# A change to a kernel

A Trainium2 kernel in Tile for eight cores. Each change is traced through the code before it is run; then its result is given, and at the end why.

## The inputs

From the reference program:

~~~python
D_MODEL = 1024
BATCH = 1
SEQ = 512
DEPTH = 1
CHUNK = 128
MLP_GROUPS = 8
MLP_GROUP_DIM = 128
MLP_WIDTH = MLP_GROUPS * MLP_GROUP_DIM
WINDOW = 128
N_Q_HEADS = 16
N_KV_HEADS = 2
HEAD_DIM = 64
Q_PER_KV = N_Q_HEADS // N_KV_HEADS
ATTN_WIDTH = N_Q_HEADS * HEAD_DIM
KV_WIDTH = N_KV_HEADS * HEAD_DIM
N_BRANCHES = 2
SPLITS = (2 * MLP_WIDTH,
          2 * MLP_WIDTH + ATTN_WIDTH,
          2 * MLP_WIDTH + ATTN_WIDTH + KV_WIDTH,
          2 * MLP_WIDTH + ATTN_WIDTH + 2 * KV_WIDTH)
IN_COLS = 2 * MLP_WIDTH + ATTN_WIDTH + 2 * KV_WIDTH + N_BRANCHES * D_MODEL
PEER_HEADS = 8
PEER_NKEYS = 128
PEER_EXPERTS = PEER_NKEYS * PEER_NKEYS
PEER_TOPK = 16
PEER_QDIM = 256
PEER_HALF = PEER_QDIM // 2
PEER_BLOCK = 128
ALPHA = (2.0 * DEPTH) ** 0.25
BETA = (8.0 * DEPTH) ** -0.25
LN_EPS = 1e-5
N_MOD = 6
kernel_name = 'hybrid_gmlp_swa_peer_block'
_drawn_inputs = setup_float32
def setup_float32(seed: int = 0) -> dict:
    key = jax.random.key(0)
    ks = jax.random.split(key, 24)
    nrm = lambda k, shape, s: jax.random.normal(k, shape, jnp.float32) * s
    L, D = DEPTH, D_MODEL
    return {
        'x': nrm(ks[0], (BATCH, SEQ, D), 1.0),
        'c': nrm(ks[1], (BATCH, D), 1.0),
        'w_ada': nrm(ks[2], (L, D, N_MOD * D), 0.1 * D ** -0.5),
        'b_ada': nrm(ks[3], (L, N_MOD * D), 0.02),
        'w_in': nrm(ks[4], (L, D, IN_COLS), D ** -0.5),
        'lnv_g': 1.0 + nrm(ks[5], (L, MLP_WIDTH), 0.02),
        'lnv_b': nrm(ks[6], (L, MLP_WIDTH), 0.02),
        'w_spatial': nrm(ks[7], (L, MLP_GROUPS, CHUNK, CHUNK), CHUNK ** -0.5),
        'b_spatial': 1.0 + nrm(ks[8], (L, MLP_GROUPS, CHUNK), 0.1),
        'attn_sinks': nrm(ks[9], (L, N_Q_HEADS), 0.5),
        'w_proj_a': nrm(ks[10], (L, MLP_WIDTH, D), BETA * MLP_WIDTH ** -0.5),
        'w_proj_b': nrm(ks[11], (L, ATTN_WIDTH, D), BETA * ATTN_WIDTH ** -0.5),
        'w_out': nrm(ks[12], (L, D, D), BETA * D ** -0.5),
        'ln1_g': 1.0 + nrm(ks[13], (L, D), 0.02),
        'ln1_b': nrm(ks[14], (L, D), 0.02),
        'w_pq': nrm(ks[15], (L, D, PEER_HEADS * PEER_QDIM), D ** -0.5),
        'sub_keys1': nrm(ks[16], (L, PEER_HEADS, PEER_NKEYS, PEER_HALF), PEER_HALF ** -0.5),
        'sub_keys2': nrm(ks[17], (L, PEER_HEADS, PEER_NKEYS, PEER_HALF), PEER_HALF ** -0.5),
        'peer_u': nrm(ks[18], (L, PEER_EXPERTS, D), D ** -0.5),
        'peer_v': nrm(ks[19], (L, PEER_EXPERTS, D), BETA * PEER_HEADS ** -0.5),
        'ln2_g': 1.0 + nrm(ks[20], (L, D), 0.02),
        'ln2_b': nrm(ks[21], (L, D), 0.02),
    }
def setup_float32(seed=0):
    import zlib
    import numpy as np
    out = dict(_drawn_inputs(seed))
    spreads = {}
    factors = {'b_ada': 3.206,
     'lnv_g': 33.676,
     'lnv_b': 32.658,
     'b_spatial': 4.131,
     'attn_sinks': 152.515,
     'ln2_g': 25.683,
     'ln2_b': 23.953,
     'w_proj_b': 3.41}
    for name, (base, spread) in spreads.items():
        noise = np.random.default_rng([zlib.crc32(name.encode()), seed]).standard_normal(out[name].shape)
        drawn = base * np.exp(spread * noise) if base else spread * noise
        out[name] = __import__('jax').numpy.asarray(drawn.astype(out[name].dtype))
    for name, factor in factors.items():
        out[name] = (out[name] * factor).astype(out[name].dtype)
    return out
def setup_inputs():
    return {k: jnp.asarray(v).astype(jnp.bfloat16) for k, v in setup_float32(0).items()}
~~~

## The kernel

This version passes the check below.

~~~python
from concourse import mybir
import concourse.bass as bass
BF = mybir.dt.bfloat16
F32 = mybir.dt.float32
I32 = mybir.dt.int32
ALU = mybir.AluOpType
ACT = mybir.ActivationFunctionType
AX = mybir.AxisListType
ET = mybir.EngineType
ALPHA = 2.0 ** 0.25
EPS = 1e-5
NPE = 4
CORES = ("core_a", "core_b", "hbm")
GROUPS = [list(range(8))]
def input_shard_spec():
    return {
        "peer_u": (None, CORES, None),
        "peer_v": (None, CORES, None),
        "w_pq": (None, None, CORES),
        "w_proj_a": (None, None, CORES),
        "w_proj_b": (None, None, CORES),
        "w_out": (None, CORES, None),
        "sub_keys1": (None, CORES, None, None),
        "sub_keys2": (None, CORES, None, None),
        "w_spatial": (None, CORES, None, None),
        "b_spatial": (None, CORES, None),
        "lnv_g": (None, CORES),
        "lnv_b": (None, CORES),
        "attn_sinks": (None, CORES),
    }
def kernel(tc, ins, outs):
    with tc.tile_pool(name="keep", bufs=1) as keep, \
            tc.tile_pool(name="ps", bufs=6, space=bass.MemoryType.PSUM) as psp, \
            tc.manual_schedule(engines={ET.PE, ET.DVE, ET.Activation, ET.Pool, ET.SP}):
        _body(tc, ins, outs[0], keep, psp)
def _body(tc, ins, out, keep, psp):
    nc = tc.nc
    V, A, P, T, S = nc.vector, nc.scalar, nc.gpsimd, nc.tensor, nc.sync
    pid = nc.sync.partition_id()
    def kt(shape, dt, name):
        return keep.tile(shape, dt, name=name)
    work_cm = tc.tile_pool(name="work", bufs=2)
    work = work_cm.__enter__()
    p1_cm = tc.tile_pool(name="p1", bufs=1)
    p1 = p1_cm.__enter__()
    def kp(shape, dt, name, tag=None):
        return p1.tile(shape, dt, name=name, tag=tag or name)
    def wt(shape, dt, name, bufs=2):
        return work.tile(shape, dt, name=name, bufs=bufs)
    def bank(name="b"):
        return psp.tile([128, 512], F32, name=name, tag="b")
    def vbank(name="v"):
        return psp.tile([128, 512], F32, name=name, tag="v", bufs=2)
    def bankb(name="b"):
        return psp.tile([128, 1024], BF, name=name, tag="b")
    bulk = []
    def ld(dst, src, depth=3, after=None):
        i = S.dma_start(out=dst, in_=src)
        deps = [after] if after is not None else []
        if len(bulk) >= depth:
            deps.append(bulk[-depth])
        for x in deps:
            tc.add_manual_dep(i.ins, x.ins.name,
                              mybir.DependencyInfo(mybir.DependencyClass.Sync, mybir.DependencyReason.DATA),
                              reason="few loads in flight")
        bulk.append(i)
    h2x = [kt([128, 8, w], BF, f"h2x{h}") for h, w in enumerate((128, 128, 256))]
    mod1e = kt([128, 8, 2], F32, "mod1e")
    mod2e = kt([128, 8, 4], F32, "mod2e")
    vste = kt([128, 8, 8], F32, "vste")
    aR = kt([128, 8, 512], BF, "aR")
    oR = [kt([128, 8, 128], BF, f"oR{n}") for n in range(4)]
    Mr = [kt([128, 1024], BF, f"Mr{n}") for n in range(4)]
    Lr = [kt([16, 3, 8, 16], BF, f"Lr{q}") for q in range(4)]
    Gd = [kt([128, 8, 256], BF, f"Gd{q}") for q in range(4)]
    Pr = [kt([128, 1024], BF, f"Pr{q}") for q in range(3)]
    Pr3 = [kt([128, w], BF, f"Pr3{h}") for h, w in enumerate((512, 384, 128))]
    Yr = [kt([128, 1024], BF, f"Yr{q}") for q in range(4)]
    w_in = ins["w_in"][0].rearrange("(k p) n -> p k n", p=128)
    w_ada = ins["w_ada"][0].rearrange("(k p) n -> p k n", p=128)
    crow = kp([8, 128], BF, "crow")
    A.dma_start(out=crow[:], in_=ins["c"][0].rearrange("(k p) -> k p", p=128))
    ada1 = kp([128, 8, 256], BF, "ada1", "t4")
    S.dma_start(out=ada1[:], in_=w_ada[:, :, bass.ds(pid * 256, 256)])
    brow1 = kp([1, 256], BF, "brow1")
    S.dma_start(out=brow1[:], in_=ins["b_ada"][:, bass.ds(pid * 256, 256)])
    xn = kp([128, 4, 1024], BF, "xn", "t8")
    xr = ins["x"][0].rearrange("(n p) d -> p n d", p=128)
    for n in range(4):
        S.dma_start(out=xn[:, n, :], in_=xr[:, n, :])
    win = kp([128, 8, 768], BF, "win")
    wv, wu, wq, wkv = (win[:, :, i * 128:(i + 1) * 128] for i in range(4))
    wg = [win[:, :, 512:640], win[:, :, 640:768]]
    hot = kp([128, 512], BF, "hot")
    V.memset(hot[:], 0.0)
    ident = kt([128, 128], BF, "ident")
    P.memset(ident[:], 1.0)
    P.affine_select(out=ident[:], in_=ident[:], pattern=[[-1, 128]], compare_op=ALU.is_equal, fill=0.0, base=0,
                    channel_multiplier=1)
    one = kt([1, 128], BF, "one")
    P.memset(one[:], 1.0)
    gate = kt([1, 16], BF, "gate")
    cc_cm = tc.collective(replica_groups=GROUPS, sems=34, shared_outs=[
        t[:] for t in h2x + [mod1e, mod2e, vste, aR] + oR + Mr + Lr + Gd + Pr + Pr3 + Yr])
    cc = cc_cm.__enter__()
    sems = iter(cc.sems)
    ngate = [0]
    def xchg(dst, src, gated=False, **kw):
        sem = next(sems)
        cc.remote_dma_broadcast_einops(dst, src, remote_sem=sem, **kw)
        cc.wait_inc(sem, 16, acquire=[dst])
        if gated:
            ngate[0] += 1
            return P.memset(gate[0:1, ngate[0]:ngate[0] + 1], 0.0)
    def warm(n):
        b = bank()
        for _ in range(n):
            T.matmul(b[:], lhsT=hot[:, 0:128], rhs=hot[:], start=True, stop=True)
    dmy = kp([1, 8], F32, "dmy")
    A.activation(dmy[0:1, 0:1], hot[0:1, 0:1], ACT.Gelu)
    warm(7)
    th = wt([8, 128], F32, "th")
    A.activation(th[:], crow[:], ACT.Tanh, scale=0.5)
    cs2 = wt([8, 128], F32, "cs2")
    V.scalar_tensor_tensor(out=cs2[:], in0=th[:], scalar=1.0, in1=crow[:], op0=ALU.add, op1=ALU.mult)
    csr = wt([8, 128], BF, "csr")
    V.tensor_scalar(out=csr[:], in0=cs2[:], scalar1=0.5, scalar2=None, op0=ALU.mult)
    b = bankb()
    T.transpose(b[:, 0:8], csr[:], ident[0:8, 0:8])
    cs = kp([128, 8], BF, "cs")
    V.tensor_copy(out=cs[:], in_=b[:, 0:8])
    warm(1)
    def pair(j):
        return slice((j // 2) * 256 + j % 2, (j // 2 + 1) * 256, 2)
    def modcols(ada, brow, n, dst, cols):
        b = bank()
        for j in range(n):
            for k in range(8):
                T.matmul(b[:, j:j + 1], lhsT=ada[:, k, cols(j)], rhs=cs[:, k:k + 1], start=(k == 0), stop=False)
            T.matmul(b[:, j:j + 1], lhsT=brow[0:1, cols(j)], rhs=one[0:1, 0:1], start=False, stop=True)
        V.tensor_copy(out=dst, in_=b[:, 0:n])
    m1 = kp([128, 2], F32, "m1")
    modcols(ada1, brow1, 2, m1[:], lambda j: slice(j * 128, (j + 1) * 128))
    g1 = xchg(mod1e[:], m1[:], True, repeat="R p f -> S p R f")
    kvo = (pid // 4) * 64
    ld(wv, w_in[:, :, bass.ds(pid * 128 + 1024, 128)], 8, g1)
    ld(wu, w_in[:, :, bass.ds(pid * 128, 128)], 8)
    wsn = kp([128, 128], BF, "wsn")
    S.dma_start(out=wsn[:], in_=ins["w_spatial"][0, 0])
    bsr = kp([1, 128], BF, "bsr")
    S.dma_start(out=bsr[:], in_=ins["b_spatial"][0])
    ld(wq, w_in[:, :, bass.ds(pid * 128 + 2048, 128)], 8)
    ld(wkv[:, :, 0:64], w_in[:, :, bass.ds(kvo + 3072, 64)], 8)
    ld(wkv[:, :, 64:128], w_in[:, :, bass.ds(kvo + 3200, 64)], 8)
    snk = kp([128, 2], BF, "snk")
    S.dma_start(out=snk[:], in_=ins["attn_sinks"][0:1, :].to_broadcast([128, 2]))
    lvg = kp([128, 1], BF, "lvg")
    S.dma_start(out=lvg[:], in_=ins["lnv_g"][0].unsqueeze(1), allow_slow_non_contiguous=True)
    lvb = kp([128, 128], BF, "lvb")
    S.dma_start(out=lvb[:], in_=ins["lnv_b"][0:1, :].to_broadcast([128, 128]))
    pu = ins["peer_u"][0].rearrange("(i p) d -> p i d", p=128)
    uTs = kt([128, 17, 1024], BF, "uTs")
    pud = ins["peer_u"][0].rearrange("(i g e) (c f) -> i c e g f", i=16, g=4, c=4)
    def ldu(lo, hi, after=None, depth=3):
        for i in range(lo, hi):
            if i < NPE:
                ld(uTs[:, i], pu[:, i, :], depth, after if i == lo else None)
            else:
                for c in range(4):
                    ld(uTs[c * 32:(c + 1) * 32, i + 1].rearrange("p (g f) -> p g f", g=4), pud[i, c], 12 if c else 9,
                       after if i == lo and c == 0 else None)
    ldu(0, 2)
    xo = kp([128, 1024], BF, "xo")
    z = [kt([128, 256], BF, f"z{h}") for h in range(2)]
    qz = kp([128, 2, 512], BF, "qz")
    P.memset(qz[64:128], 0.0)
    maskb = kt([128, 256], BF, "maskb")
    P.memset(maskb[:], 0.0)
    P.affine_select(out=maskb[:], in_=maskb[:], pattern=[[-1, 256]], compare_op=ALU.is_ge, fill=-1e30, base=128,
                    channel_multiplier=1)
    P.affine_select(out=maskb[:], in_=maskb[:], pattern=[[1, 256]], compare_op=ALU.is_ge, fill=-1e30, base=-1,
                    channel_multiplier=-1)
    P.memset(xo[64:128, :], 0.0)
    mhalf = kt([128, 8], F32, "mhalf")
    P.memset(mhalf[:], -0.5)
    iot = kt([128, 128, 16], BF, "iot")
    ioi = kt([128, 256], I32, "ioi")
    sel = kt([128, 16], BF, "sel")
    selq = kt([128, 2, 32], BF, "selq")
    with nc.allow_low_precision("0/1 values"):
        V.tensor_reduce(out=sel[:], in_=ident[:].rearrange("p (r q) -> p q r", r=8), axis=AX.X, op=ALU.add)
    V.memset(selq[:], 0.0)
    for n in range(2):
        V.tensor_copy(out=selq[:, n, n * 16:(n + 1) * 16], in_=sel[:])
    sc1p = kp([128, 8], F32, "sc1p")
    sh1 = mod1e[:, 0:4, :].rearrange("p r j -> p (r j)")
    hT = kp([128, 8, 512], BF, "hT")
    V.tensor_scalar(out=sc1p[:].rearrange("p (r j) -> p r j", j=2), in0=mod1e[:, 4:8, :], scalar1=1.0,
                    scalar2=None, op0=ALU.add)
    for h in range(2):
        tb = [bankb(), bankb(), bankb()]
        place = [(0, 0), (0, 1), (0, 2), (0, 3), (1, 0), (2, 0), (2, 1), (2, 2)]
        for n in (2 * h, 2 * h + 1):
            for k in range(8):
                e, o = place[k]
                T.transpose(tb[e][:, o * 256 + (n % 2) * 128:o * 256 + (n % 2 + 1) * 128],
                            xn[:, n, k * 128:(k + 1) * 128], ident[:])
        for k in (0, 5, 1, 2, 6, 3, 7, 4):
            e, o = place[k]
            src = tb[e][:, o * 256:(o + 1) * 256]
            dst = hT[:, k, h * 256:(h + 1) * 256]
            if k < 5:
                V.tensor_scalar(out=dst, in0=src, scalar1=sc1p[:, k:k + 1], scalar2=sh1[:, k:k + 1],
                                op0=ALU.mult, op1=ALU.add)
            else:
                A.activation(dst, src, ACT.Identity, bias=sh1[:, k:k + 1], scale=sc1p[:, k:k + 1])
    wsm = kp([128, 128], BF, "wsm")
    P.affine_select(out=wsm[:], in_=wsn[:], pattern=[[-1, 128]], compare_op=ALU.is_ge, fill=0.0, base=0,
                    channel_multiplier=1)
    vg = kp([128, 4, 128], F32, "vg")
    vst = kp([128, 4, 2], F32, "vst")
    for n in range(4):
        b = bank()
        for k in range(8):
            T.matmul(b[:, 0:128], lhsT=hT[:, k, n * 128:(n + 1) * 128], rhs=wv[:, k, :], start=(k == 0), stop=(k == 7))
        A.activation(vg[:, n], b[:, 0:128], ACT.Gelu)
        bs6 = wt([128, 6], F32, "bs6")
        V.bn_stats(out=bs6[:], in_=vg[:, n])
        V.bn_aggr(out=vst[:, n], in_=bs6[:])
    gv = xchg(vste[:], vst[:].rearrange("p n s -> p (n s)"), True, repeat="R p f -> S p R f")
    ld(wg[0], w_in[:, :, bass.ds(pid * 128 + 3328, 128)], 3, gv)
    ld(wg[1], w_in[:, :, bass.ds(pid * 128 + 4352, 128)])
    brow2 = kp([1, 512], BF, "brow2")
    S.dma_start(out=brow2[:], in_=ins["b_ada"][:, bass.ds(pid * 512 + 2048, 512)])
    ada2 = kp([128, 8, 512], BF, "ada2", "t8")
    ld(ada2[:, 0:4], w_ada[:, 0:4, bass.ds(pid * 512 + 2048, 512)])
    ld(ada2[:, 4:8], w_ada[:, 4:8, bass.ds(pid * 512 + 2048, 512)])
    wpa = kp([128, 8, 128], BF, "wpa")
    wpb = kp([128, 8, 128], BF, "wpb")
    wor = kp([128, 1024], BF, "wor")
    wpq = kt([128, 8, 256], BF, "wpq")
    skT = kt([128, 2, 128], BF, "skT")
    skn = kp([128, 2, 128], BF, "skn")
    l1r = kt([128, 2, 256], BF, "l1r")
    for j, n1 in enumerate(("ln1_g", "ln1_b")):
        for c in range(4):
            S.dma_start(out=l1r[c * 32:(c + 1) * 32, j],
                        in_=ins[n1][0:1, c * 256:(c + 1) * 256].to_broadcast([32, 256]))
    ldu(2, 4)
    wpr = ins["w_pq"][0].rearrange("(c b p j) n -> c p b (j n)", c=4, b=4, j=2)
    def ldrest(after):
        ld(wpa[:], ins["w_proj_a"][0].rearrange("(k p) n -> p k n", p=128), 3, after)
        ld(wor[:], ins["w_out"][0])
        ld(wpb[:], ins["w_proj_b"][0].rearrange("(k p) n -> p k n", p=128))
    def ldrest2(after):
        ld(wpq[0:32].rearrange("p (b j) n -> p b (j n)", j=2), wpr[0], 6, after)
        for c in range(1, 4):
            ld(wpq[c * 32:(c + 1) * 32].rearrange("p (b j) n -> p b (j n)", j=2), wpr[c], 6)
        S.dma_start(out=skn[:, 0], in_=ins["sub_keys1"][0, 0])
        S.dma_start(out=skn[:, 1], in_=ins["sub_keys2"][0, 0])
        xov = ins["x"][0].rearrange("(n s) d -> n s d", n=4)
        for n in range(4):
            S.dma_start(out=xo[n * 16:(n + 1) * 16, :], in_=xov[n, bass.ds(pid * 16, 16), :])
    def projT(w):
        b = bank()
        for k in range(8):
            T.matmul(b[:], lhsT=w[:, k, :], rhs=hT[:, k, :], start=(k == 0), stop=(k == 7))
        return b
    uT = kp([128, 512], BF, "uT")
    b = projT(wu)
    A.activation(uT[:], b[:], ACT.Gelu)
    A.activation(dmy[0:1, 1:2], hot[0:1, 0:1], ACT.Exp)
    q32 = wt([128, 32], F32, "q32", 1)
    V.tensor_reduce(out=q32[:], in_=ident[:].rearrange("p (c t) -> p t c", c=4), axis=AX.X, op=ALU.add)
    avg4 = kt([128, 128], F32, "avg4")
    V.tensor_scalar(out=avg4[:].rearrange("p (c t) -> p c t", c=4), in0=q32[:].unsqueeze(1).broadcast_to([128, 4, 32]),
                    scalar1=0.25, scalar2=None, op0=ALU.mult)
    avg8 = kt([128, 128], F32, "avg8")
    V.tensor_scalar(out=avg8[:].rearrange("p (c t) -> p c t", c=8), in0=sel[:].unsqueeze(1).broadcast_to([128, 8, 16]),
                    scalar1=0.125, scalar2=None, op0=ALU.mult)
    onef = kt([1, 128], F32, "onef")
    V.memset(onef[:], 1.0)
    epsc = kt([128, 1], F32, "epsc")
    V.memset(epsc[:], EPS / ALPHA ** 2)
    epsr = kt([1, 2], F32, "epsr")
    V.memset(epsr[0:1, 0:1], 0.0)
    V.memset(epsr[0:1, 1:2], EPS / ALPHA ** 2)
    regr = kt([128, 2, 2, 128], BF, "regr")
    V.memset(regr[:], 0.0)
    for m in range(2):
        for e in range(2):
            V.tensor_copy(out=regr[:, m, e].rearrange("p (c x t) -> p c x t", c=4, x=2)[:, :, e],
                          in_=ident[:].rearrange("p (c x t) -> p c x t", c=4, x=2)[:, :, m])
    tw = bankb()
    T.transpose(tw[:, 0:128], wsm[:], ident[:])
    wsT = kp([128, 128], BF, "wsT")
    V.tensor_copy(out=wsT[:], in_=tw[:, 0:128])
    b = projT(wq)
    vv4 = vste[:].rearrange("p r (n s) -> p r n s", s=2)
    sq = wt([128, 8, 4], F32, "sq")
    V.tensor_tensor(out=sq[:], in0=vv4[:, :, :, 0], in1=vv4[:, :, :, 0], op=ALU.mult)
    mean = wt([128, 4], F32, "mean")
    V.tensor_reduce(out=mean[:], in_=vv4[:, :, :, 0].rearrange("p r n -> p n r"), axis=AX.X, op=ALU.add)
    V.tensor_tensor(out=sq[:], in0=sq[:], in1=vv4[:, :, :, 1], op=ALU.add)
    V.tensor_scalar(out=mean[:], in0=mean[:], scalar1=0.125, scalar2=None, op0=ALU.mult)
    ex2 = wt([128, 4], F32, "ex2")
    V.tensor_reduce(out=ex2[:], in_=sq[:].rearrange("p r n -> p n r"), axis=AX.X, op=ALU.add)
    msq = wt([128, 4], F32, "msq")
    V.tensor_tensor(out=msq[:], in0=mean[:], in1=mean[:], op=ALU.mult)
    var = wt([128, 4], F32, "var")
    V.scalar_tensor_tensor(out=var[:], in0=ex2[:], scalar=0.125, in1=msq[:], op0=ALU.mult, op1=ALU.subtract)
    V.tensor_scalar(out=var[:], in0=var[:], scalar1=EPS, scalar2=EPS, op0=ALU.add, op1=ALU.max)
    rst = wt([128, 4], F32, "rst")
    P.tensor_tensor(out=rst[:], in0=var[:], in1=mhalf[:, 0:4], op=ALU.pow)
    nsnk = kp([128, 2], F32, "nsnk")
    V.tensor_scalar(out=nsnk[:], in0=snk[:], scalar1=-1.0, scalar2=None, op0=ALU.mult)
    lvgf = kp([128, 1], F32, "lvgf")
    V.tensor_copy(out=lvgf[:], in_=lvg[:])
    V.tensor_scalar(out=qz[0:64, 0], in0=b[0:64, :], scalar1=0.125, scalar2=None, op0=ALU.mult)
    A.activation(qz[0:64, 1], b[64:128, :], ACT.Copy, scale=0.125)
    kT = kp([128, 512], BF, "kT")
    xp = bank()
    T.matmul(xp[:, 0:128], lhsT=lvb[:], rhs=wsT[:], start=True, stop=False)
    T.matmul(xp[:, 0:128], lhsT=one[0:1, :], rhs=bsr[0:1, :], start=False, stop=True)
    xb = kp([128, 128], F32, "xb")
    A.copy(out=xb[:], in_=xp[:, 0:128])
    b = projT(wkv)
    A.copy(out=kT[:], in_=b[:])
    vn = kp([128, 4, 128], BF, "vn")
    mx = bank()
    for n in range(4):
        V.tensor_scalar(out=vn[:, n], in0=vg[:, n], scalar1=mean[:, n:n + 1], scalar2=rst[:, n:n + 1],
                        op0=ALU.subtract, op1=ALU.mult)
        T.matmul(mx[:, n * 128:(n + 1) * 128], lhsT=vn[:, n], rhs=wsT[:], start=True, stop=True)
    am = wt([128, 512], BF, "am", 1)
    V.scalar_tensor_tensor(out=am[:].rearrange("p (n t) -> p n t", n=4), in0=mx[:].rearrange("p (n t) -> p n t", n=4),
                           scalar=lvgf[:, 0:1], in1=xb[:].unsqueeze(1).broadcast_to([128, 4, 128]), op0=ALU.mult,
                           op1=ALU.add)
    aT = kp([128, 512], BF, "aT")
    V.tensor_tensor(out=aT[:], in0=am[:], in1=uT[:], op=ALU.mult)
    ga = xchg(aR[:], aT[:], True, repeat="R p f -> S p R f")
    ldrest(ga)
    P.iota(iot[:], [[1, 128], [0, 16]], base=0, channel_multiplier=0, allow_small_or_imprecise_dtypes=True)
    P.iota(ioi[:], [[0, 2], [1, 128]], base=0, channel_multiplier=0)
    gb = [vbank("gb0"), vbank("gb1")]
    def gateproj(j, lo, hi):
        for k in range(lo, hi):
            T.matmul(gb[j][:], lhsT=wg[j][:, k, :], rhs=hT[:, k, :], start=(k == 0), stop=(k == 7))
    gateproj(0, 0, 2)
    sm = kp([128, 4, 2], F32, "sm")
    nm = kp([128, 4, 2], F32, "nm")
    es = kp([128, 4, 2], F32, "es")
    rs = kp([128, 4, 2], F32, "rs")
    prs = [kp([128, 2, 256], BF, f"pr{n}") for n in range(4)]
    kbs = [1, 0, 0, 0]
    scs = []
    for n in range(4):
        kb = kbs[n]
        nk = 2 - kb
        b = bank()
        sc = b[:].rearrange("p (h y) -> p h y", h=2)[:, :, 0:nk * 128]
        for h in range(2):
            T.matmul(sc[:, h], lhsT=ident[:], rhs=maskb[:, kb * 128:256], start=True, stop=False)
            T.matmul(sc[:, h], lhsT=qz[:, h, n * 128:(n + 1) * 128],
                     rhs=kT[:, (n - 1 + kb) * 128:(n + 1) * 128], start=False, stop=True)
        scs.append(sc)
    def softmax(n):
        nk = 2 - kbs[n]
        mxs = wt([128, 2], F32, "mxs")
        V.tensor_reduce(out=mxs[:], in_=scs[n], axis=AX.X, op=ALU.max)
        V.scalar_tensor_tensor(out=nm[:, n], in0=mxs[:], scalar=-1.0, in1=nsnk[:], op0=ALU.mult, op1=ALU.min)
        for h in range(2):
            A.activation(prs[n][:, h, 0:nk * 128], scs[n][:, h], ACT.Exp, bias=nm[:, n, h:h + 1],
                         accum_out=sm[:, n, h:h + 1])
        if n % 2:
            g = slice(n - 1, n + 1)
            sd = wt([128, 2, 2], F32, "sd")
            V.tensor_tensor(out=sd[:], in0=nm[:, g], in1=snk[:].unsqueeze(1).broadcast_to([128, 2, 2]), op=ALU.add)
            A.activation(es[:, g], sd[:], ACT.Exp)
    def scaled(g):
        V.tensor_tensor(out=sm[:, g], in0=sm[:, g], in1=es[:, g], op=ALU.add)
        V.reciprocal(out=rs[:, g], in_=sm[:, g])
        for n in range(g.start, g.stop):
            nk = 2 - kbs[n]
            for h in range(2):
                V.tensor_scalar(out=prs[n][:, h, 0:nk * 128], in0=prs[n][:, h, 0:nk * 128], scalar1=rs[:, n, h:h + 1],
                                scalar2=None, op0=ALU.mult)
    os = kp([128, 512], BF, "os")
    pTs = {}
    def ptrans(n):
        nk = 2 - kbs[n]
        b = bankb()
        for h in range(2):
            for y in range(nk):
                T.transpose(b[:, (h * nk + y) * 128:(h * nk + y + 1) * 128], prs[n][:, h, y * 128:(y + 1) * 128],
                            ident[:])
        pTs[n] = wt([128, 512], BF, "pT", 4)
        if n % 2:
            V.tensor_copy(out=pTs[n][:, 0:nk * 256], in_=b[:, 0:nk * 256])
        else:
            A.copy(out=pTs[n][:, 0:nk * 256], in_=b[:, 0:nk * 256])
    def pv(n):
        nk = 2 - kbs[n]
        oT = bank("oT")
        for y in range(nk):
            for h in range(2):
                T.matmul(oT[h * 64:(h + 1) * 64, 0:128], lhsT=va[:, n - 1 + kbs[n] + y, :],
                         rhs=pTs[n][:, (h * nk + y) * 128:(h * nk + y + 1) * 128], start=(y == 0), stop=(y == nk - 1))
        A.copy(out=os[:, n * 128:(n + 1) * 128], in_=oT[:, 0:128])
        return xchg(oR[n][:], os[:, n * 128:(n + 1) * 128], n == 3, repeat="R p f -> S p R f")
    for n in range(4):
        softmax(n)
    gs = kp([128, 2, 512], BF, "gs")
    va = kp([128, 4, 64], BF, "va")
    b = bankb()
    for n in range(4):
        T.transpose(b[:, n * 64:(n + 1) * 64], kT[64:128, n * 128:(n + 1) * 128], ident[64:128, 64:128])
    A.copy(out=va[:].rearrange("p n f -> p (n f)"), in_=b[:, 0:256])
    scaled(slice(0, 2))
    gateproj(0, 2, 4)
    m2 = kp([128, 4], F32, "m2")
    modcols(ada2, brow2, 4, m2[:], pair)
    xchg(mod2e[:], m2[:], repeat="R p f -> S p R f")
    mA = bank("mA")
    def merga(lo, hi):
        for r in range(lo, hi):
            T.matmul(mA[:], lhsT=wpa[:, r, :], rhs=aR[:, r, :], start=(r == 0), stop=(r == 7))
    gateproj(0, 4, 6)
    ptrans(0)
    ptrans(1)
    scaled(slice(2, 4))
    gateproj(0, 6, 8)
    pv(0)
    pv(1)
    gateproj(1, 0, 3)
    ptrans(2)
    ptrans(3)
    gateproj(1, 3, 5)
    pv(2)
    ldrest2(pv(3))
    gateproj(1, 5, 8)
    m2f = mod2e[:].rearrange("p r j -> p (r j)")
    g12 = kt([128, 16], BF, "g12")
    for j, off in ((0, 0), (1, 24)):
        V.tensor_scalar(out=g12[:, j * 8:j * 8 + 8], in0=m2f[:, off:off + 8], scalar1=1.0, scalar2=1.0 / ALPHA,
                        op0=ALU.add, op1=ALU.mult)
    mcol = kp([128, 16], BF, "mcol")
    V.tensor_copy(out=mcol[:], in_=m2f[:, 8:24])
    grow = kt([128, 1024], BF, "grow")
    def growrow(j):
        bs = []
        for hf in range(2):
            b = bank()
            for k in range(4):
                kk = j * 8 + hf * 4 + k
                T.matmul(b[:, pair(k)], lhsT=g12[:, kk:kk + 1].to_broadcast([128, 128]), rhs=ident[:],
                         start=True, stop=True)
            bs.append(b)
        return bs
    def growin(bs):
        for hf in range(2):
            w = wor[:, hf * 512:(hf + 1) * 512]
            V.tensor_tensor(out=w, in0=w, in1=bs[hf][:], op=ALU.mult)
    def growout(bs):
        for hf in range(2):
            A.copy(out=grow[:, hf * 512:(hf + 1) * 512], in_=bs[hf][:])
    def utrans(i, b=None, ks=range(8)):
        b = bankb() if b is None else b
        for k in ks:
            for c in range(4):
                o = c * 256 + k // 2 * 64 + k % 2
                T.transpose(b[c * 32:(c + 1) * 32, k * 128:(k + 1) * 128], uTs[:, i, o:o + 63:2], ident[:])
        return b
    def uevac(i, b, eng):
        if eng is V:
            V.tensor_copy(out=uTs[:, i], in_=b[:])
        else:
            A.copy(out=uTs[:, i], in_=b[:])
    def uturn(i):
        V.transpose(uTs[:, i].bitcast(F32), uTs[:, i + 1].bitcast(F32).rearrange("p (g b j) -> p b g j", g=4, b=4))
    def uprep(i, eng):
        uevac(i, utrans(i), eng)
    def sktrans():
        b = bankb()
        for j in range(2):
            T.transpose(b[:, j * 128:(j + 1) * 128], skn[:, j], ident[:])
        return b
    def gatecols(j):
        b = gb[j]
        tg = wt([128, 512], BF, "tg", bufs=2)
        A.activation(tg[:], b[:], ACT.Tanh, scale=0.5)
        V.tensor_scalar(out=gs[:, j], in0=tg[:], scalar1=0.5, scalar2=0.5, op0=ALU.mult, op1=ALU.add)
    gatecols(0)
    growin(growrow(0))
    gatecols(1)
    mb = bank()
    for v in range(2):
        for j in range(2):
            for c in range(4):
                T.matmul(mb[c * 32:(c + 1) * 32, v * 256 + j:(v + 1) * 256:2],
                         lhsT=mcol[:, v * 8 + 2 * c + j:v * 8 + 2 * c + j + 1].to_broadcast([128, 32]), rhs=ident[:],
                         start=True, stop=True, skip_group_check=True)
    hA = kp([128, 256], F32, "hA")
    hB = kp([128, 256], F32, "hB")
    V.scalar_tensor_tensor(out=hA[:], in0=mb[:, 256:512], scalar=1.0, in1=l1r[:, 0], op0=ALU.add, op1=ALU.mult)
    V.scalar_tensor_tensor(out=hB[:], in0=mb[:, 256:512], scalar=1.0, in1=l1r[:, 1], op0=ALU.add, op1=ALU.mult)
    merga(0, 8)
    tA = kp([128, 512], BF, "tA", "vn")
    def gateda(c):
        V.tensor_tensor(out=tA[:, c], in0=mA[:, c], in1=gs[:, 0, c], op=ALU.mult)
    gateda(slice(0, 256))
    A.activation(dmy[0:1, 2:3], hot[0:1, 0:1], ACT.Gelu)
    mg = kp([128, 512], BF, "mg", "kT")
    def mergeb(n):
        c = slice(n * 128, (n + 1) * 128)
        mB = bank("mB")
        for r in range(8):
            T.matmul(mB[:, 0:128], lhsT=wpb[:, r, :], rhs=oR[n][:, r, :], start=(r == 0), stop=(r == 7))
        tB = wt([128, 128], BF, "tB")
        V.tensor_tensor(out=tB[:], in0=mB[:, 0:128], in1=gs[:, 1, c], op=ALU.mult)
        V.tensor_tensor(out=mg[:, c], in0=tA[:, c], in1=tB[:], op=ALU.add)
    def mixmul(n):
        bs = [bank(), bank()]
        for hf in range(2):
            T.matmul(bs[hf][:], lhsT=mg[:, n * 128:(n + 1) * 128], rhs=wor[:, hf * 512:(hf + 1) * 512], start=True,
                     stop=True)
        return bs
    def mixout(n, bs):
        pm = wt([128, 1024], BF, "pm", 4)
        for hf in range(2):
            if hf and n == 0:
                V.tensor_copy(out=pm[:, 512:1024], in_=bs[hf][:])
            else:
                A.copy(out=pm[:, hf * 512:(hf + 1) * 512], in_=bs[hf][:])
        return xchg(Mr[n][:], pm[:], n % 2 == 1, rearrange="R (S p) f -> S (R p) f")
    def mix(n):
        return mixout(n, mixmul(n))
    mergeb(0)
    mergeb(1)
    V.tensor_tensor(out=hB[:], in0=hB[:], in1=mb[:, 0:256], op=ALU.add)
    mix(0)
    gm1 = mix(1)
    gateda(slice(256, 512))
    mergeb(2)
    ldu(4, 5, gm1)
    ldu(5, 6, bulk[-1])
    mergeb(3)
    bsk = sktrans()
    mix(2)
    A.copy(out=skT[:].rearrange("p s f -> p (s f)"), in_=bsk[:, 0:256])
    h2 = kt([128, 2, 8, 32], BF, "h2")
    ybs, sts = {}, {}
    def mixsum(hf, mid=None):
        b = vbank("yb")
        for c in range(4):
            T.matmul(b[c * 32:(c + 1) * 32, 0:256], lhsT=ident[:, hf * 32:(hf + 1) * 32],
                     rhs=xo[:, c * 256:(c + 1) * 256], start=True, stop=False)
        for m in range(2):
            if m and mid is not None:
                mid()
            for c in range(4):
                T.matmul(b[c * 32:(c + 1) * 32, 0:256], lhsT=selq[:, m], rhs=Mr[2 * hf + m][:, c * 256:(c + 1) * 256],
                         start=False, stop=(m == 1))
        ybs[hf] = b
    def moments(src, new):
        bs = new([128, 6], F32, "bs")
        V.bn_stats(out=bs[:], in_=src)
        mv = new([128, 2], F32, "mv")
        V.bn_aggr(out=mv[:], in_=bs[:])
        V.scalar_tensor_tensor(out=mv[:, 1:2], in0=mv[:, 0:1], scalar=mv[:, 0:1], in1=mv[:, 1:2], op0=ALU.mult,
                               op1=ALU.add)
        return mv
    later = []
    def epsbank():
        b = bank()
        T.matmul(b[:, 0:2], lhsT=onef[:], rhs=epsr[:], start=True, stop=False)
        return b
    def meanrstd(b, mv, avg, new, onact):
        T.matmul(b[:, 0:2], lhsT=avg[:], rhs=mv[:], start=onact, stop=True)
        mean = b[:, 0:1]
        nv = new([128, 1], F32, "nv")
        V.tensor_scalar(out=nv[:], in0=mean, scalar1=mean, scalar2=b[:, 1:2], op0=ALU.mult, op1=ALU.subtract)
        r = new([128, 1], F32, "r") if onact else kt([128, 1], F32, f"r{len(later)}")
        if onact:
            A.activation(r[:], nv[:], ACT.Abs_reciprocal_sqrt, scale=-1.0, bias=epsc[:, 0:1])
        else:
            V.tensor_scalar(out=nv[:], in0=nv[:], scalar1=-1.0, scalar2=EPS / ALPHA ** 2, op0=ALU.mult, op1=ALU.max)
            P.tensor_tensor(out=r[:], in0=nv[:], in1=mhalf[:, 0:1], op=ALU.pow)
        return mean, r
    def norm1stats(hf):
        sts[hf] = (epsbank(), moments(ybs[hf][:, 0:256], wt))
    def residual(hf, y, mean, r):
        tx = wt([128, 256], F32, "tx", bufs=2)
        V.scalar_tensor_tensor(out=tx[:], in0=y, scalar=mean, in1=l1r[:, 0], op0=ALU.subtract, op1=ALU.mult)
        V.scalar_tensor_tensor(out=z[hf][:], in0=tx[:], scalar=r[:, 0:1], in1=l1r[:, 1], op0=ALU.mult, op1=ALU.add)
    def norm1(hf):
        mean, r = meanrstd(*sts[hf], avg4, wt, False)
        y = ybs[hf][:, 0:256]
        th = wt([128, 256], F32, "th")
        V.scalar_tensor_tensor(out=th[:], in0=y, scalar=mean, in1=hA[:], op0=ALU.subtract, op1=ALU.mult)
        hp = wt([128, 256], BF, "hp")
        for j, c in enumerate((slice(0, 256),) if hf else (slice(0, 128), slice(128, 256))):
            V.scalar_tensor_tensor(out=hp[:, c], in0=th[:, c], scalar=r[:, 0:1], in1=hB[:, c], op0=ALU.mult,
                                   op1=ALU.add)
            h = h2[:, hf].rearrange("p k t -> p (k t)")[:, c]
            V.transpose(h, hp[:, c].rearrange("p (b j s) -> p b s j", s=2, j=32))
            g = xchg(h2x[2 * hf + j][:], h, hf == 0 and j == 1, repeat="R p f -> S p R f")
        later.append((hf, y, mean, r))
        return g
    bu0 = bankb()
    mixsum(0, lambda: utrans(0, bu0, range(4)))
    bm3 = mixmul(3)
    norm1stats(0)
    utrans(0, bu0, range(4, 8))
    mixout(3, bm3)
    g4 = norm1(0)
    uevac(0, bu0, A)
    uprep(1, A)
    ldu(6, 16, g4)
    uprep(2, A)
    mixsum(1)
    h2r = [h[:].rearrange("p r (k t) -> p r k t", t=32) for h in h2x]
    def h2k(hf, k):
        return h2r[2][:, :, k, :] if hf else h2r[k // 4][:, :, k % 4, :]
    sbank = {}
    pqs = [oR[2 * h][:, 0:4, :].rearrange("p (j q) t -> p j q t", q=2) for h in range(2)]
    def queries(hf):
        bs = [bank(), bank()]
        for j, ks in ((0, range(4)), (1, range(4)), (0, range(4, 8)), (1, range(4, 8))):
            b = bs[j]
            for k in ks:
                T.matmul(b[:, 0:256].rearrange("p (r t) -> p r t", r=8), lhsT=wpq[:, k, j * 128:(j + 1) * 128],
                         rhs=h2k(hf, k), start=(k == 0), stop=(k == 7))
            for q in range(2) if ks[0] else ():
                dst = pqs[hf][:, j, q].rearrange("p (r t) -> p r t", r=8)
                src = b[:, 0:256].rearrange("p (r q t) -> p q r t", r=8, q=2)[:, q]
                A.copy(out=dst, in_=src)
    def scores(q):
        b = bank()
        for j in range(2):
            T.matmul(b[:, j * 128:(j + 1) * 128], lhsT=pqs[q // 2][:, j, q % 2], rhs=skT[:, j], start=True, stop=True)
        sbank[q] = b
    norm1stats(1)
    residual(*later[0])
    uprep(3, A)
    bg = growrow(1)
    growout(bg)
    norm1(1)
    residual(*later[1])
    queries(0)
    p1_cm.__exit__(None, None, None)
    work_cm.__exit__(None, None, None)
    p2_cm = tc.tile_pool(name="p2", bufs=1, reuse_waits="tile")
    p2 = p2_cm.__enter__()
    def w2(shape, dt, name, bufs=2, tag=None):
        return p2.tile(shape, dt, name=name, bufs=bufs, tag=tag or name)
    pv_ = ins["peer_v"][0].rearrange("(i p) d -> p i d", p=128)
    vv = []
    for i in range(16):
        v = p2.tile([128, 1024], BF, name=f"vv{i}")
        ld(v[:], pv_[:, i], 4)
        vv.append(v)
    l2r = kt([128, 2, 128], BF, "l2r")
    for j, n2 in enumerate(("ln2_g", "ln2_b")):
        for c in range(8):
            S.dma_start(out=l2r[c * 16:(c + 1) * 16, j],
                        in_=ins[n2][0:1, c * 128:(c + 1) * 128].to_broadcast([16, 128]))
    H = p2.tile([128, 2, 16, 256], BF, name="H")
    ohb = p2.tile([128, 2, 128, 16], BF, name="ohb")
    def route_steps(q):
        sk = w2([128, 256], I32, "sk")
        V.scalar_tensor_tensor(out=sk[:], in0=sbank[q][:, 0:256].bitcast(I32), scalar=-128, in1=ioi[:],
                               op0=ALU.bitwise_and, op1=ALU.bitwise_or)
        yield
        skf = sk[:].bitcast(F32)
        tv = w2([128, 2, 16], F32, "tv")
        mrs = [w2([128, 128], F32, f"mr{s}") for s in range(2)]
        for s in range(2):
            V.max(out=tv[:, s, 0:8], in_=skf[:, s * 128:(s + 1) * 128])
            yield
        for s in range(2):
            V.match_replace(out=mrs[s][:], in_to_replace=tv[:, s, 0:8], in_values=skf[:, s * 128:(s + 1) * 128],
                            imm_value=-3e38)
            yield
        for s in range(2):
            V.max(out=tv[:, s, 8:16], in_=mrs[s][:])
            yield
        tvi = tv[:].bitcast(I32)
        ix = w2([128, 2, 16], I32, "ix")
        cd = w2([128, 100], F32, "cd")
        code = w2([128, 100], I32, "code")
        V.tensor_scalar(out=ix[:, 0], in0=tvi[:, 0], scalar1=127, scalar2=7, op0=ALU.bitwise_and,
                        op1=ALU.logical_shift_left)
        yield
        V.tensor_scalar(out=ix[:, 1], in0=tvi[:, 1], scalar1=127, scalar2=None, op0=ALU.bitwise_and)
        yield
        for a0, na, nbb, o in ((0, 4, 16, 0), (4, 12, 3, 64)):
            n = na * nbb
            V.tensor_tensor(out=cd[:, o:o + n].rearrange("p (a b) -> p a b", a=na),
                            in0=tv[:, 0, a0:a0 + na].unsqueeze(2).broadcast_to([128, na, nbb]),
                            in1=tv[:, 1, 0:nbb].unsqueeze(1).broadcast_to([128, na, nbb]), op=ALU.add)
            yield
        for a0, na, nbb, o in ((0, 4, 16, 0), (4, 12, 3, 64)):
            n = na * nbb
            V.tensor_tensor(out=code[:, o:o + n].rearrange("p (a b) -> p a b", a=na),
                            in0=ix[:, 0, a0:a0 + na].unsqueeze(2).broadcast_to([128, na, nbb]),
                            in1=ix[:, 1, 0:nbb].unsqueeze(1).broadcast_to([128, na, nbb]), op=ALU.bitwise_or)
            yield
        cm = w2([128, 100], I32, "cm")
        V.scalar_tensor_tensor(out=cm[:], in0=cd[:].bitcast(I32), scalar=-16384, in1=code[:], op0=ALU.bitwise_and,
                               op1=ALU.bitwise_or)
        yield
        cmf = cm[:].bitcast(F32)
        tp = w2([128, 16], F32, "tp")
        V.max(out=tp[:, 0:8], in_=cmf)
        yield
        mr2 = w2([128, 100], F32, "mr2")
        V.match_replace(out=mr2[:], in_to_replace=tp[:, 0:8], in_values=cmf, imm_value=-3e38)
        yield
        V.max(out=tp[:, 8:16], in_=mr2[:])
        yield
        dd = w2([128, 16], F32, "dd")
        V.tensor_scalar(out=dd[:], in0=tp[:], scalar1=tp[:, 0:1], scalar2=None, op0=ALU.subtract)
        yield
        te = w2([128, 16], F32, "te")
        A.activation(te[:], dd[:], ACT.Tanh, scale=0.5)
        yield
        L = w2([128, 48], BF, "L")
        ij = w2([128, 2, 16], I32, "ij")
        tpi = tp[:].bitcast(I32)
        V.tensor_scalar(out=ij[:, 0], in0=tpi, scalar1=7, scalar2=127, op0=ALU.logical_shift_right,
                        op1=ALU.bitwise_and)
        yield
        V.tensor_scalar(out=ij[:, 1], in0=tpi, scalar1=127, scalar2=None, op0=ALU.bitwise_and)
        yield
        V.tensor_copy(out=L[:, 16:48], in_=ij[:].rearrange("p a b -> p (a b)"))
        yield
        om = w2([128, 16], F32, "om")
        V.tensor_scalar(out=om[:], in0=te[:], scalar1=-1.0, scalar2=1.0, op0=ALU.mult, op1=ALU.add)
        yield
        V.reciprocal(out=om[:], in_=om[:])
        yield
        ew = w2([128, 16], F32, "ew")
        V.scalar_tensor_tensor(out=ew[:], in0=te[:], scalar=1.0, in1=om[:], op0=ALU.add, op1=ALU.mult)
        yield
        zs = w2([128, 1], F32, "zs")
        V.tensor_reduce(out=zs[:], in_=ew[:], axis=AX.X, op=ALU.add)
        yield
        rz = w2([128, 1], F32, "rz")
        V.reciprocal(out=rz[:], in_=zs[:])
        yield
        V.tensor_scalar(out=L[:, 0:16], in0=ew[:], scalar1=rz[:, 0:1], scalar2=None, op0=ALU.mult)
        yield
        xchg(Lr[q][:], L[:].rearrange("p (a k) -> p a k", a=3), rearrange="R (S p) a k -> S p a R k")
    def route(qa, qb, mid=None):
        steps = [route_steps(qa), route_steps(qb)]
        turn = 0
        while steps:
            steps = [g for g in steps if next(g, 0) is None]
            turn += 1
            if turn == 12 and mid is not None:
                mid()
    ohs = {}
    lrows = {}
    def listrows(q):
        bt = bankb()
        for a in range(3):
            T.transpose(bt[:, a * 16:(a + 1) * 16], Lr[q][:, a].rearrange("p r k -> p (r k)"), ident[0:16, 0:16])
        LT = lrows[q] = w2([128, 3, 16], BF, "LT", 4)
        A.copy(out=LT[:].rearrange("p a t -> p (a t)"), in_=bt[:, 0:48])
    def lists(q):
        LT = lrows[q]
        oa, ob = (aR[:, h * 4:h * 4 + 4, :].rearrange("p a (b t) -> p (a b) t", t=16) if q % 2 else
                  ohb[:, h] for h in range(2))
        def row(a):
            return LT[:, a].unsqueeze(1).broadcast_to([128, 128, 16])
        V.tensor_tensor(out=oa, in0=iot[:], in1=row(1), op=ALU.is_equal)
        V.tensor_tensor(out=oa, in0=oa, in1=row(0), op=ALU.mult)
        V.tensor_tensor(out=ob, in0=iot[:], in1=row(2), op=ALU.is_equal)
        ohs[q] = (oa, ob)
    def gatesteps(q):
        oa, ob = ohs[q]
        Gs = w2([128, 8, 16, 16], BF, "Gs", 1)
        for t4 in range(4):
            b = bank()
            for t in range(t4 * 4, t4 * 4 + 4):
                T.matmul(b[:, (t % 4) * 128:(t % 4 + 1) * 128], lhsT=ob[:, :, t], rhs=oa[:, :, t], start=True, stop=True)
            A.copy(out=Gs[:].rearrange("p s i t -> p (s i) t")[:, :, t4 * 4:t4 * 4 + 4],
                   in_=b[:].rearrange("p (t c) -> p c t", t=4))
            if t4 < 3:
                yield
        xchg(Gd[q][:], Gs[:].rearrange("p s i t -> p s (i t)"), rearrange="R p S f -> S p R f")
        yield
    def gates(q):
        for _ in gatesteps(q):
            pass
    def hidden(i2, hf, mid=None):
        b = bank()
        for i in (2 * i2, 2 * i2 + 1):
            for k in range(8):
                T.matmul(b[:, (i % 2) * 256:(i % 2 + 1) * 256].rearrange("p (r t) -> p r t", r=8),
                         lhsT=uTs[:, i, slice(k * 128, (k + 1) * 128) if i < NPE else pair(k)], rhs=h2k(hf, k), start=(k == 0), stop=(k == 7))
            if mid is not None and i == 2 * i2:
                mid()
        A.activation(H[:, hf, 2 * i2:2 * i2 + 2].rearrange("p i t -> p (i t)"), b[:], ACT.Gelu)
    def up(*ii):
        for i in ii:
            uprep(i, A)
    Hv = H[:].rearrange("p h i (r q t) -> p h i r q t", r=8, q=2)
    outv = out[0].rearrange("(q r p) d -> q r p d", r=8, q=4)
    def gated(q):
        PT = w2([128, 16, 128], BF, "PT")
        gv = Gd[q][:].rearrange("p r (i t) -> p i r t", i=16)
        for i4 in range(4):
            V.tensor_tensor(out=PT[:, i4 * 4:i4 * 4 + 4].rearrange("p i (r t) -> p i r t", r=8),
                            in0=Hv[:, q // 2, i4 * 4:i4 * 4 + 4, :, q % 2, :], in1=gv[:, i4 * 4:i4 * 4 + 4], op=ALU.mult)
        return PT
    def both(q, *hs):
        st = gatesteps(q)
        for h in hs:
            hidden(*h, mid=lambda: next(st))
            next(st)
    hidden(0, 0, lambda: (scores(0), scores(1)))
    hidden(1, 0)
    route(0, 1)
    queries(1)
    hidden(0, 1)
    scores(2)
    scores(3)
    for i in range(4, 10):
        uturn(i)
    hidden(1, 1)
    hidden(2, 0)
    hidden(2, 1)
    hidden(3, 0)
    listrows(0)
    route(2, 3)
    uturn(10)
    uturn(11)
    lists(0)
    hidden(3, 1)
    hidden(4, 0)
    listrows(1)
    hidden(4, 1)
    uturn(12)
    uturn(13)
    lists(1)
    hidden(5, 0)
    listrows(2)
    hidden(5, 1)
    both(0, (6, 0), (6, 1))
    uturn(14)
    uturn(15)
    lists(2)
    listrows(3)
    both(1, (7, 0), (7, 1))
    p0 = gated(0)
    lists(3)
    gates(2)
    x1 = z
    def experts(q, PT, mid=None):
        bs = []
        pp = w2([128, 1024], BF, "pp", 2, "t2")
        def evac(hf):
            V.tensor_tensor(out=pp[:, hf * 512:(hf + 1) * 512], in0=bs[hf][:], in1=grow[:, hf * 512:(hf + 1) * 512],
                            op=ALU.mult)
        for hf in range(2):
            bs.append(vbank())
            for i in range(16):
                T.matmul(bs[hf][:], lhsT=PT[:, i], rhs=vv[i][:, hf * 512:(hf + 1) * 512], start=(i == 0),
                         stop=(i == 15))
                if mid is not None and hf == 0 and i == 12:
                    mid()
            evac(hf)
        if q < 3:
            xchg(Pr[q][:], pp[:], rearrange="R (S p) f -> S (R p) f")
    def lastexperts(PT, mid, end):
        lo = 0
        for j, w in enumerate((512, 384, 128)):
            b = bank()
            for i in range(16):
                T.matmul(b[:, 0:w], lhsT=PT[:, i], rhs=vv[i][:, lo:lo + w], start=(i == 0), stop=(i == 15))
                if j == 0 and i == 12:
                    mid()
                if j == 1 and i == 8:
                    end[0]()
            pp = w2([128, w], BF, f"pl{j}", 1)
            V.tensor_tensor(out=pp[:], in0=b[:, 0:w], in1=grow[:, lo:lo + w], op=ALU.mult)
            gp = xchg(Pr3[j][:], pp[:], j == 2, rearrange="R (S p) f -> S (R p) f")
            lo += w
        end[1](gp)
    def norm2(q):
        eb = bank()
        b = bank()
        for e in range(2):
            T.matmul(b[:, 0:128], lhsT=regr[:, q % 2, e], rhs=x1[q // 2][:, e * 128:(e + 1) * 128], start=(e == 0),
                     stop=False, skip_group_check=True)
        for e in range(2):
            for c in range(4):
                o = (2 * c + e) * 128
                rhs = Pr[q][:, o:o + 128] if q < 3 else Pr3[0][:, o:o + 128] if o < 512 \
                    else Pr3[1][:, o - 512:o - 384] if o < 896 else Pr3[2][:]
                T.matmul(b[c * 32:(c + 1) * 32, 0:128], lhsT=selq[:, e], rhs=rhs, start=False, stop=(e == 1),
                         skip_group_check=True)
        mv = moments(b[:, 0:128], w2)
        yield
        mean, r = meanrstd(eb, mv, avg8, w2, True)
        t1 = w2([128, 128], F32, "t1")
        V.scalar_tensor_tensor(out=t1[:], in0=b[:, 0:128], scalar=mean, in1=l2r[:, 0], op0=ALU.subtract,
                               op1=ALU.mult)
        yo = w2([128, 128], BF, "yo")
        V.scalar_tensor_tensor(out=yo[:], in0=t1[:], scalar=r[:, 0:1], in1=l2r[:, 1], op0=ALU.mult, op1=ALU.add)
        n = 1 if q < 3 else 2
        for j in range(n):
            w = 1024 // n
            xchg(Yr[q][:, j * w:(j + 1) * w].rearrange("p (c f) -> p c f", f=128), yo[j * 128 // n:(j + 1) * 128 // n],
                 repeat="R (c t) f -> S (R t) c f", sizes={"c": 8 // n})
        yield
    def store(q, after=None):
        i = S.dma_start(out=outv[q], in_=Yr[q][:])
        if after is not None:
            tc.add_manual_dep(i.ins, after.ins.name,
                              mybir.DependencyInfo(mybir.DependencyClass.Sync, mybir.DependencyReason.DATA),
                              reason="behind the last partial exchange")
    p1_ = gated(1)
    experts(0, p0, lambda: gates(3))
    p2_ = gated(2)
    n2 = [norm2(q) for q in range(4)]
    def first():
        next(n2[0])
    def second():
        next(n2[0])
        next(n2[1])
        store(0)
    def third():
        next(n2[1])
        next(n2[2])
        store(1)
    experts(1, p1_, first)
    p3_ = gated(3)
    experts(2, p2_, second)
    lastexperts(p3_, third, (lambda: next(n2[2]), lambda g: store(2, g)))
    next(n2[3])
    next(n2[3])
    for j, eng in enumerate((S, A)):
        eng.dma_start(out=outv[3][:, :, j * 512:(j + 1) * 512], in_=Yr[3][:, j * 512:(j + 1) * 512])
    cc_cm.__exit__(None, None, None)
    p2_cm.__exit__(None, None, None)
~~~

## The check

Each version is built for the chip and then run in the instruction-level simulator with its race detector on. The run must end, and the outputs must be finite and agree with the reference within bounds. A version can fail by a data race, a semaphore race, a deadlock, NaN or inf, wrong values, a read of memory that it has not written, or a refusal by the build. The simulator fills memory that was never written with NaN and refuses most reads of bytes that still belong to an earlier tile. Tile gives a tile its slot at its first write; tiles of one tag take their slots in the order in which the code first writes them, while other ready work may be reordered; a deadlock over slots is found when the kernel is built.

## Change 1, to the kernel above

~~~diff
--- before.py
+++ after.py
@@ -246,12 +246,12 @@
         for c in range(4):
             S.dma_start(out=l1r[c * 32:(c + 1) * 32, j],
                         in_=ins[n1][0:1, c * 256:(c + 1) * 256].to_broadcast([32, 256]))
-    ldu(2, 4)
     wpr = ins["w_pq"][0].rearrange("(c b p j) n -> c p b (j n)", c=4, b=4, j=2)
     def ldrest(after):
         ld(wpa[:], ins["w_proj_a"][0].rearrange("(k p) n -> p k n", p=128), 3, after)
         ld(wor[:], ins["w_out"][0])
         ld(wpb[:], ins["w_proj_b"][0].rearrange("(k p) n -> p k n", p=128))
+        ldu(2, 4)
     def ldrest2(after):
         ld(wpq[0:32].rearrange("p (b j) n -> p b (j n)", j=2), wpr[0], 6, after)
         for c in range(1, 4):
@@ -421,10 +421,6 @@
     m2 = kp([128, 4], F32, "m2")
     modcols(ada2, brow2, 4, m2[:], pair)
     xchg(mod2e[:], m2[:], repeat="R p f -> S p R f")
-    mA = bank("mA")
-    def merga(lo, hi):
-        for r in range(lo, hi):
-            T.matmul(mA[:], lhsT=wpa[:, r, :], rhs=aR[:, r, :], start=(r == 0), stop=(r == 7))
     gateproj(0, 4, 6)
     ptrans(0)
     ptrans(1)
@@ -504,21 +500,25 @@
     hB = kp([128, 256], F32, "hB")
     V.scalar_tensor_tensor(out=hA[:], in0=mb[:, 256:512], scalar=1.0, in1=l1r[:, 0], op0=ALU.add, op1=ALU.mult)
     V.scalar_tensor_tensor(out=hB[:], in0=mb[:, 256:512], scalar=1.0, in1=l1r[:, 1], op0=ALU.add, op1=ALU.mult)
-    merga(0, 8)
     tA = kp([128, 512], BF, "tA", "vn")
-    def gateda(c):
-        V.tensor_tensor(out=tA[:, c], in0=mA[:, c], in1=gs[:, 0, c], op=ALU.mult)
-    gateda(slice(0, 256))
+    tB = kp([128, 512], BF, "tB")
+    mg = kp([128, 512], BF, "mg", "kT")
     A.activation(dmy[0:1, 2:3], hot[0:1, 0:1], ACT.Gelu)
-    mg = kp([128, 512], BF, "mg", "kT")
+    def merga(h):
+        c = slice(h * 256, (h + 1) * 256)
+        m = bank("mA")
+        for r in range(8):
+            T.matmul(m[:, 0:256], lhsT=wpa[:, r, :], rhs=aR[:, r, c], start=(r == 0), stop=(r == 7))
+        V.tensor_tensor(out=tA[:, c], in0=m[:, 0:256], in1=gs[:, 0, c], op=ALU.mult)
     def mergeb(n):
         c = slice(n * 128, (n + 1) * 128)
-        mB = bank("mB")
+        m = bank("mB")
         for r in range(8):
-            T.matmul(mB[:, 0:128], lhsT=wpb[:, r, :], rhs=oR[n][:, r, :], start=(r == 0), stop=(r == 7))
-        tB = wt([128, 128], BF, "tB")
-        V.tensor_tensor(out=tB[:], in0=mB[:, 0:128], in1=gs[:, 1, c], op=ALU.mult)
-        V.tensor_tensor(out=mg[:, c], in0=tA[:, c], in1=tB[:], op=ALU.add)
+            T.matmul(m[:, 0:128], lhsT=wpb[:, r, :], rhs=oR[n][:, r, :], start=(r == 0), stop=(r == 7))
+        V.tensor_tensor(out=tB[:, c], in0=m[:, 0:128], in1=gs[:, 1, c], op=ALU.mult)
+    def merged(n):
+        c = slice(n * 128, (n + 1) * 128)
+        V.tensor_tensor(out=mg[:, c], in0=tA[:, c], in1=tB[:, c], op=ALU.add)
     def mixmul(n):
         bs = [bank(), bank()]
         for hf in range(2):
@@ -537,14 +537,17 @@
         return mixout(n, mixmul(n))
     mergeb(0)
     mergeb(1)
+    merga(0)
+    merged(0)
+    merged(1)
     V.tensor_tensor(out=hB[:], in0=hB[:], in1=mb[:, 0:256], op=ALU.add)
+    mergeb(2)
     mix(0)
     gm1 = mix(1)
-    gateda(slice(256, 512))
-    mergeb(2)
-    ldu(4, 5, gm1)
-    ldu(5, 6, bulk[-1])
+    merga(1)
+    merged(2)
     mergeb(3)
+    merged(3)
     bsk = sktrans()
     mix(2)
     A.copy(out=skT[:].rearrange("p s f -> p (s f)"), in_=bsk[:, 0:256])
~~~

### Trace

1. The diff, hunk by hunk.
   - Hunk 1 moves `ldu(2, 4)` from before `wpr` to the end of `ldrest`. It touches `uTs[:, 2]`, `uTs[:, 3]` and the `bulk` list.
   - Hunk 2 deletes the early `mA = bank("mA")` and the old `merga(lo, hi)`. It touches PSUM tag "b".
   - Hunk 3 rewrites the merge. `tB` becomes one `[128, 512]` tile of p1, `mg` is created earlier (tag "kT"), `merga(h)` takes its own bank for 256 columns, and `merged(n)` does the add. `gateda` goes.
   - Hunk 4 reorders the calls: `mergeb(2)` moves before `mix(0)`, and `merga(1)`, `merged(2)`, `merged(3)` are added. It deletes `gateda(slice(256, 512))`, `ldu(4, 5, gm1)` and `ldu(5, 6, bulk[-1])`.

2. Hunk 1. `ldrest(ga)` is called after the `aR` exchange, so rows 2 and 3 now load after `wpa`, `wor`, `wpb`. With i = 2 and 3, both below `NPE = 4`, the call is `ld(uTs[:, i], pu[:, i, :], 3, None)`, which depends on `bulk[-3]`. At that point `bulk` holds far more than three entries. The readers are `uprep(2, A)` and `uprep(3, A)`, much later in the text, and they read what these loads write. `ldu` is defined before `ldrest` is called. This closes.

3. Hunks 2 and 3, PSUM. Can the new banks run out? Tag "b" has 6 slots. Around the merge the tiles come in this order: two from `growrow(0)`, `mb`, mB for 0, mB for 1, mA for half 0, mB for 2, then two for `mix(0)`.
   - `growrow(0)` is read by `growin`, issued before `mb`.
   - `mb` is last read by `V.tensor_tensor(out=hB[:], in0=hB[:], in1=mb[:, 0:256], op=ALU.add)`, which precedes `mergeb(2)` and `mix(0)`. mB for 2 is the seventh tile and the `mix(0)` pair the eighth and ninth, so by the ninth three earlier tiles must have released their slots.
   - Each release comes from a DVE instruction issued earlier, whose own inputs come from earlier PE work. No cycle appears.

4. Hunk 3, matmul groups. `T.matmul(m[:, 0:256], lhsT=wpa[:, r, :], rhs=aR[:, r, c], start=(r == 0), stop=(r == 7))` accumulates over r = 0..7 in one bank with a single group open. The Trainium skill's PSUM page says that the first matmul of a group clears the written-bits over its bank and quadrants; here no other group is open in that bank. The output of 256 fp32 is 1 KiB of a 2 KiB bank. `rhs` is 256 columns of a `[128, 8, 512]` tile, so h = 0 gives 0:256 and h = 1 gives 256:512. Legal.

5. Hunk 3, the values. `merged(0)` reads `tA[:, 0:128]`, written by `merga(0)`, and `tB[:, 0:128]`, written by `mergeb(0)`. `merged(1)` reads 128:256 of both, from `merga(0)` and `mergeb(1)`. `merged(2)` reads 256:384 after `merga(1)` and `mergeb(2)`. `merged(3)` reads 384:512 after `merga(1)` and `mergeb(3)`. `mix(0)`, `mix(1)`, `mix(2)` follow the `merged` of their own index, and `mixmul(3)` comes later still. Every slice has its writer first. `tB` in bf16 keeps the earlier precision.

6. Shared slots. `tA` shares tag "vn" and `mg` tag "kT". The last reads of `vn` are the spatial matmuls. The last reads of `kT` are the attention scores and the `va` transposes. All are issued before the first writes of `tA` and `mg`, which are in `merga(0)` and `merged(0)`. Creating `mg` earlier takes no slot, since a slot comes with the first write. Closes.

7. Space, since the pools are nearly full. Rounding tiles up to 32 bytes per partition:
   - keep: 69056 (shared outputs) + 34816 (`uTs`) + 19328 (the rest) = 123200.
   - p1: 64480 before, plus 1024 for the new `tB`, gives 65504.
   - work, without the old `tB` (2 × 256): 23104.
   - Sum: 211808 bytes. The SBUF page gives about 208 KiB usable, or about 212,800, so about 1,000 bytes remain. It fits on this count.

8. Hunk 4, the exchanges. The semaphores come from `iter(cc.sems)` in call order, and no `xchg` is added or dropped, so the count against `sems=34` is unchanged. `gm1 = mix(1)` is still assigned, but its users were the two deleted `ldu` calls. Dropping a dependent load leaves no wait without an increment.

9. Hunk 4, the deleted loads. Which bytes did they write? `ldu(4, 5, ...)` has i = 4, not below `NPE`, so it takes the else branch: four DMAs into `uTs[c * 32:(c + 1) * 32, i + 1]`, which is `uTs[:, 5]`. `ldu(5, 6, ...)` likewise fills `uTs[:, 6]`. Is either row loaded elsewhere in the changed code? The remaining calls are:
   - `ldu(0, 2)`: rows 0, 1.
   - `ldu(2, 4)` in `ldrest`: rows 2, 3.
   - `ldu(6, 16, g4)`: i = 6..15, rows 7..16.

   Rows 5 and 6 receive no load. Row 4 is never a load target in either version.

10. Who reads rows 5 and 6? `for i in range(4, 10): uturn(i)` runs `V.transpose(uTs[:, i].bitcast(F32), uTs[:, i + 1].bitcast(F32)...)`.
    - i = 4 reads `uTs[:, 5]` and writes `uTs[:, 4]`.
    - i = 5 reads `uTs[:, 6]` and writes `uTs[:, 5]`.
    - i = 6 reads `uTs[:, 7]`, which is loaded.
    - i = 9 reads row 10, also loaded.

    Could another writer fill row 5 before i = 4? `uevac` writes rows 0..3 only, from `uprep(1..3)` and `uevac(0, bu0, A)`. `uturn(5)` writes row 5, but it follows `uturn(4)` and itself reads row 6. No writer exists.

11. Does the missing data matter? `uTs` comes from `kt`, a keep pool with bufs=1, and under its own tag, so rows 5 and 6 have no earlier tile's content; they are bytes never written, which the simulator fills with NaN. `hidden(2, 0)` computes i = 4 and 5 with `lhsT=uTs[:, i, ... pair(k)]`, so experts 4 and 5 of the hidden activations would take those bytes, and `gated` then multiplies them into `PT`, which reaches every output row. The first illegal event is the read in `uturn(4)`; NaN further on is its consequence.

12. `ldu(6, 16, g4)` with depths 9 and 12 uses `bulk[-9]` and `bulk[-12]`; the list is long enough without the eight deleted entries. Nothing hangs there.

13. Weighing. The merge rewrite of hunks 2 and 3 closes on order, banks, bytes and values. The certain fault, on every schedule, is the deletion of the loads of `uTs[:, 5]` and `uTs[:, 6]` while `uturn(4)` and `uturn(5)` still read them. The forecast is a read of memory never written, met at `uturn(4)`; NaN in the hidden activations would be the next symptom.

Verdict before the run: it reads memory that it has not written, or goes out of bounds (chance of passing: 2 in 100).

### Result

The version read memory that it had not written, or went out of bounds.

~~~text
concourse.bass_interp.WorkerFailure: Worker process crashed during simulation: 1 (exit code 1), 2 (exit code 1), 3 (exit code 1), 4 (exit code 1), 5 (exit code 1), 6 (exit code 1), 7 (exit code 1), 8 (exit code 1)
Worker 1 raised RuntimeError: Attempt to read data for sbuf tensor uTs_227 (id: 59) accessed memory that's uninitialized
(The other workers' errors are in this exception's `raised`, and on stderr.)
~~~

## Trying a fix

Steps 9 and 10 found this fault: the tensor of the message, `uTs_227`, is `uTs`, whose rows 5 and 6 lost their loads while `uturn(4)` and `uturn(5)` still read them. The eight DMAs of the two deleted `ldu` calls must return, behind `gm1`.

~~~diff
--- before.py
+++ after.py
@@ -547,4 +547,6 @@
     merga(1)
     merged(2)
+    ldu(4, 5, gm1)
+    ldu(5, 6, bulk[-1])
     mergeb(3)
     merged(3)
~~~

With the two calls back, `ldu` again loads rows 0 to 3 and 5 to 16, so each `uturn` reads written bytes. The calls stand after `mix(1)` and before `mergeb(3)`, as in the passing kernel, and add no tile and no semaphore. The read stopped the first run early, so a later fault or wrong values could still show. Chance of passing: 92 in 100.

The patched version passed the check.

The run confirms that loading rows 5 and 6 again closes the fault, and that the rewritten merge passes with it; no run tested hunk 1 or the merge alone, and the patched version was not run on a chip. The patch cures the fault and gives up only the deletion of the two calls. "must return, behind `gm1`" is too strong: the data must be loaded before `uturn(4)`, and just before `ldu(6, 16, g4)` would also do by the code.

## Why change 1 failed

The deciding rule comes from the check and the message: a version can fail by a read of memory that it has not written, and the read of `uTs[:, 5]` by the `V.transpose` of `uturn(4)` is such an error. Before the change the two `ldu` calls wrote rows 5 and 6, and Tile makes each transpose wait for the loads of the row that it reads.

By the code a chip would be harmed too (not run): `hidden(2, hf)` would use whatever bytes SBUF held as `uTs` weights, and each output row whose gates pick those experts takes them in.

The trace in hindsight. The forecast was right. Step 9 decided it by listing the remaining `ldu` ranges, and step 10 followed rows 5 and 6 to their readers.

Step 8 is false in "its users were the two deleted `ldu` calls": only `ldu(4, 5, gm1)` takes `gm1`, while the other takes `bulk[-1]`. Step 11 is false in "experts 4 and 5": `i` indexes blocks of 128, so blocks 4 and 5 are 256 of the core's 2048 experts.

Step 7 recounts to 211808 bytes with about 1,000 left. The patched version passed with the same merge rewrite, so the doubts of steps 3 to 8 about banks, order, values and space raise no failure in the simulator.

To carry over. When a change drops load calls, list each row that the remaining loads write, with any index shift such as `i + 1`, and compare the list with each row that later code reads.
